# A change to a kernel

A Trainium2 kernel in Tile for eight cores. Each change is traced through the code before it is run; then its result is given, and at the end why.

## The inputs

From the reference program:

~~~python
D_MODEL = 1024
BATCH = 1
SEQ = 1024
DEPTH = 2
GRID_W = 64
CTX_LEN = 256
W_CONV = D_MODEL
W_LRU = D_MODEL
W_EVEN = W_CONV + W_LRU
N_LRU_HEADS = 8
LRU_HEAD_DIM = W_LRU // N_LRU_HEADS
CONV_WIDTH = 31
CONV_PAD = (15, 15)
SHORT_CONV_WIDTH = 4
SHORT_CONV_PAD = (2, 1)
LRU_C = 8.0
W_POOL = 2 * D_MODEL
POOL_WINDOWS = (2, 4, 8, 16)
N_POOL_GROUPS = len(POOL_WINDOWS)
POOL_GROUP_DIM = W_POOL // N_POOL_GROUPS
N_EVEN = (DEPTH + 1) // 2
N_ODD = DEPTH // 2
RMS_EPS = 1e-6
LN_EPS = 1e-5
kernel_name = "hybrid_conv_rglru_pool_prefix_dit"
_drawn_inputs = setup_float32
def setup_float32(seed: int = 0) -> dict:
    key = jax.random.key(0)
    ks = jax.random.split(key, 32)
    f32 = jnp.float32
    def nrm(k, shape, s):
        return s * jax.random.normal(k, shape, f32)
    ua = jax.random.uniform(ks[20], (N_EVEN, 2, W_LRU), f32, 0.9, 0.999)
    pa = ua ** (1.0 / LRU_C)
    lam = jnp.log(pa) - jnp.log1p(-pa)
    return {
        "x": nrm(ks[0], (BATCH, SEQ, D_MODEL), 1.0),
        "c": nrm(ks[1], (BATCH, D_MODEL), 1.0),
        "ctx": nrm(ks[2], (BATCH, CTX_LEN, D_MODEL), 1.0),
        "c_ctx": nrm(ks[3], (D_MODEL,), 1.0),
        "norm_g": 1.0 + nrm(ks[4], (DEPTH, D_MODEL), 0.1),
        "mod_w": nrm(ks[5], (DEPTH, D_MODEL, 3 * D_MODEL), 0.5 * D_MODEL ** -0.5),
        "mod_b": nrm(ks[6], (DEPTH, 3 * D_MODEL), 0.02),
        "ev_w_in": nrm(ks[7], (N_EVEN, D_MODEL, 3 * W_CONV + 2 * W_LRU), D_MODEL ** -0.5),
        "ev_conv_w": nrm(ks[8], (N_EVEN, CONV_WIDTH, W_CONV), CONV_WIDTH ** -0.5),
        "ev_conv_b": nrm(ks[9], (N_EVEN, W_CONV), 0.02),
        "ev_ln_g": 1.0 + nrm(ks[10], (N_EVEN, W_CONV), 0.1),
        "ev_ln_b": nrm(ks[11], (N_EVEN, W_CONV), 0.02),
        "ev_sconv_w": nrm(ks[12], (N_EVEN, SHORT_CONV_WIDTH, W_LRU), SHORT_CONV_WIDTH ** -0.5),
        "ev_sconv_b": nrm(ks[13], (N_EVEN, W_LRU), 0.02),
        "ev_w_r": nrm(ks[14], (N_EVEN, 2, N_LRU_HEADS, LRU_HEAD_DIM, LRU_HEAD_DIM), LRU_HEAD_DIM ** -0.5),
        "ev_b_r": nrm(ks[15], (N_EVEN, 2, W_LRU), 0.02),
        "ev_w_i": nrm(ks[16], (N_EVEN, 2, N_LRU_HEADS, LRU_HEAD_DIM, LRU_HEAD_DIM), LRU_HEAD_DIM ** -0.5),
        "ev_b_i": nrm(ks[17], (N_EVEN, 2, W_LRU), 0.02),
        "ev_lam": lam,
        "ev_w_out": nrm(ks[18], (N_EVEN, W_EVEN, D_MODEL), W_EVEN ** -0.5),
        "od_w_in": nrm(ks[21], (N_ODD, D_MODEL, 2 * W_POOL), D_MODEL ** -0.5),
        "od_w_grp": nrm(ks[22], (N_ODD, N_POOL_GROUPS, POOL_GROUP_DIM, POOL_GROUP_DIM), POOL_GROUP_DIM ** -0.5),
        "od_scale": 1.0 + nrm(ks[23], (N_ODD, W_POOL), 0.1),
        "od_w_out": nrm(ks[24], (N_ODD, W_POOL, D_MODEL), W_POOL ** -0.5),
        "final_g": 1.0 + nrm(ks[25], (D_MODEL,), 0.1),
    }
def setup_float32(seed=0):
    import zlib
    import numpy as np
    out = dict(_drawn_inputs(seed))
    spreads = {}
    factors = {'ctx': 9.584,
     'ev_conv_b': 8.0,
     'ev_ln_g': 6.256,
     'ev_ln_b': 32.485,
     'ev_b_r': 51.438,
     'ev_b_i': 25.016,
     'od_scale': 3.492}
    for name, (base, spread) in spreads.items():
        noise = np.random.default_rng([zlib.crc32(name.encode()), seed]).standard_normal(out[name].shape)
        drawn = base * np.exp(spread * noise) if base else spread * noise
        out[name] = __import__('jax').numpy.asarray(drawn.astype(out[name].dtype))
    for name, factor in factors.items():
        out[name] = (out[name] * factor).astype(out[name].dtype)
    return out
def setup_inputs():
    return {k: jnp.asarray(v).astype(jnp.bfloat16) for k, v in setup_float32(0).items()}
~~~

## The kernel

This version passes the check below. Lines that stand in the diff are not repeated here, as marked.

~~~python
import numpy as np
import ml_dtypes
from concourse import mybir
import concourse.bass as bass
from concourse.libnrt import PhysicalAddress, logical_to_physical_core_id
from concourse.kernels.custom_comms.operand import get_peer_info
BF = mybir.dt.bfloat16
F = mybir.dt.float32
AF = mybir.ActivationFunctionType
OP = mybir.AluOpType
ALL = ("core_a", "core_b", "hbm")
GROUPS = [list(range(8))]
def input_shard_spec():
    return {
        "x": (None, ALL, None),
        "ctx": (None, ALL, None),
        "mod_w": (None, None, ALL),
        "mod_b": (None, ALL),
        "ev_conv_w": (None, None, ALL),
        "ev_conv_b": (None, ALL),
        "ev_sconv_w": (None, None, ALL),
        "ev_sconv_b": (None, ALL),
        "ev_w_r": (None, None, ALL, None, None),
        "ev_w_i": (None, None, ALL, None, None),
        "ev_b_r": (None, None, ALL),
        "ev_b_i": (None, None, ALL),
        "ev_lam": (None, None, ALL),
    }
def _constants():
    ident = np.zeros((128, 144), np.float32)
    ident[np.arange(128), 8 + np.arange(128)] = 1.0
    mask = np.zeros((128, 32), np.float32)
    mask[np.arange(128), np.arange(128) % 32] = 1.0
    early = np.concatenate([ident, mask], axis=1)
    pools = []
    for w in (2, 4, 8, 16):
        m = np.zeros((128, 128), np.float32)
        for t in range(128):
            r, s = divmod(t, 64)
            lo, hi = max(s - w // 2, 0), min(s + w // 2, 64)
            m[r * 64 + lo:r * 64 + hi, t] += 1.0 / (hi - lo)
            m[t, t] -= 1.0
        pools.append(m)
    late = np.concatenate(pools, axis=1)
    return early.astype(ml_dtypes.bfloat16), late.astype(ml_dtypes.bfloat16)
def kernel(tc, ins, outs):
    engines = {mybir.EngineType.PE, mybir.EngineType.Activation, mybir.EngineType.DVE,
               mybir.EngineType.Pool, mybir.EngineType.SP}
    with tc.manual_schedule(engines=engines):
        _emit(tc, ins, outs)
def _emit(tc, ins, outs):
    nc = tc.nc
    V, S, P, T, Q = nc.vector, nc.scalar, nc.gpsimd, nc.tensor, nc.sync
    out = outs[0]
    ins = {k: v[tuple(slice(None) for _ in v.shape)] for k, v in ins.items()}
    early_np, late_np = _constants()
    early_d = nc.inline_tensor(early_np, name="c_early")
    late_d = nc.inline_tensor(late_np, name="c_late")
    sb = tc.sbuf_pool(name="sb", bufs=1)
    pool = sb.__enter__()
    se = tc.sbuf_pool(name="se", bufs=1)
    cur = [se.__enter__()]
    def keep(shape, dt, name, tag=None):
        return pool.tile(shape, dt, name=name, tag=tag or name)
    def tile(shape, dt, name, tag=None):
        return cur[0].tile(shape, dt, name=name, tag=tag or name)
    DEP = mybir.DependencyInfo(mybir.DependencyClass.Sync, mybir.DependencyReason.DATA)
    def after(inst, marker):
        tc.add_manual_dep(inst.ins, marker.ins.name, DEP, reason="DMA queue order")
        return inst
    modv = [keep([128, 8, 6], F, "modv%d" % l) for l in range(2)]
    hT = tile([128, 8, 8, 128], BF, "hT")
    hcT = tile([128, 8, 256], BF, "hcT")
    ucT = keep([128, 8, 128], BF, "ucT")
    ybT = keep([128, 8, 128], BF, "ybT")
    sgaT = keep([128, 8, 128], BF, "sgaT")
    coll = tc.collective(replica_groups=GROUPS, sems=10,
                         shared_outs=[t[:] for t in (modv[0], modv[1], hT, hcT, ucT, ybT, sgaT)])
    cc = coll.__enter__()
    sems = list(cc.sems)
    def gather(dst, src, pat):
        sem = sems.pop(0)
        inc = cc.remote_dma_broadcast_einops(dst, src, remote_sem=sem, repeat=pat)
        cc.wait_inc(sem, inc, acquire=[dst])
    def alltoall(dst, src, pat):
        sem = sems.pop(0)
        inc = cc.remote_dma_broadcast_einops(dst, src, remote_sem=sem, rearrange=pat)
        cc.wait_inc(sem, inc, acquire=[dst])
    psum = tc.psum_pool(name="ps", bufs=1)
    pp = psum.__enter__()
    def bank2(name, dt=F):
        return pp.tile([128, 1024 if dt == F else 2048], dt, name=name, tag="A", bufs=2)
    def bank1(name, dt=F):
        return pp.tile([128, 512 if dt == F else 1024], dt, name=name, tag="B", bufs=4)
    rows_e = keep([16, 128], BF, "rows_e")
    rows_f = keep([22, 128], BF, "rows_f")
    cst = keep([128, 176], BF, "cst")
    ident = cst[:, 8:136]
# ... lines 99 to 111 stand in the diff
    P.dma_start(out=cwr[:], in_=ins["ev_conv_w"][0])
    rows_l = keep([12, 128], BF, "rows_l")
    P.dma_start(out=rows_l[0:1, :], in_=ins["ev_conv_b"])
    P.dma_start(out=rows_l[1:5, :], in_=ins["ev_sconv_w"][0])
    P.dma_start(out=rows_l[5:6, :], in_=ins["ev_sconv_b"])
    P.dma_start(out=rows_l[6:8, :], in_=ins["ev_b_r"][0])
    P.dma_start(out=rows_l[8:10, :], in_=ins["ev_b_i"][0])
    P.dma_start(out=rows_l[10:12, :], in_=ins["ev_lam"][0])
    pid = nc.sync.partition_id()
    VA, VG, GA, XB, GB = range(5)
    win = tile([128, 5, 8, 128], BF, "win")
    def load_win(b):
        return Q.dma_start(
            out=win[:, b],
            in_=ins["ev_w_in"][0][:, bass.ds(pid * 128 + b * 1024, 128)].rearrange("(k p) c -> p k c", p=128))
    load_win(XB)
    Q.dma_start(out=ct[:], in_=ins["ctx"][0])
    eps_t = keep([128, 2], F, "eps_t")
    V.memset(eps_t[:, 0:1], 1e-6)
    V.memset(eps_t[:, 1:2], 1e-5)
    ones = keep([128, 128], BF, "ones")
    V.memset(ones[:], 1.0 / 1024)
    one1 = keep([128, 128], BF, "one1")
    V.memset(one1[:], 1.0)
    xbp = tile([128, 1028], BF, "xbp")
    xcp = tile([128, 260], BF, "xcp")
    V.memset(xbp[:, 0:2], 0.0)
    V.memset(xbp[:, 1026:1028], 0.0)
    V.memset(xcp[:, 0:2], 0.0)
    V.memset(xcp[:, 258:260], 0.0)
    Xg = tile([128, 4, 264], BF, "Xg")
    V.memset(Xg[:, :, 0:4], 0.0)
    V.memset(Xg[:, :, 260:264], 0.0)
    pe_ = bank1("ps_rows_e", BF)
    T.transpose(pe_[:, 0:16], rows_e[:], ident[0:16, 0:16])
    scv = tile([128, 8, 2], BF, "scv")
    S.activation(scv[:].rearrange("p k v -> p v k"), pe_[:, 0:16].rearrange("p (v k) -> p v k", v=2), AF.Silu)
    pf_ = bank1("ps_rows_f", BF)
    T.transpose(pf_[:, 0:22], rows_f[:], ident[0:22, 0:22])
    ve = keep([128, 22], F, "ve")
    V.tensor_copy(ve[:], pf_[:, 0:22])
    g_n = ve[:, 0:16].rearrange("p (l k) -> p l k", l=2)
    mb = ve[:, 16:22].rearrange("p (l j) -> p l j", l=2)
    def mod_mine(l, mw):
        ps = bank1("ps_mod%d" % l)
        for j in range(3):
            for k in range(8):
                T.matmul(ps[:, 2 * j:2 * j + 2], lhsT=mw[:, k, j * 128:(j + 1) * 128], rhs=scv[:, k, :],
                         start=(k == 0), stop=(k == 7))
        mine = keep([128, 6], F, "modm%d" % l)
        mk = V.tensor_tensor(out=mine[:].rearrange("p (j v) -> p j v", v=2),
                             in0=ps[:, 0:6].rearrange("p (j v) -> p j v", v=2),
                             in1=mb[:, l].unsqueeze(2).broadcast_to([128, 3, 2]), op=OP.add)
        gather(modv[l][:], mine[:], "R p f -> S p R f")
        return mk
    def mod_all(l):
        mv = modv[l][:].rearrange("p r (j v) -> p (r j) v", v=2)
        sc = keep([128, 8, 2], F, "mods%d" % l)
# ... lines 170 to 180 stand in the diff
    rx = rstd_of(ssx[:], 1024, 0, "rx")
    xn = tile([128, 1024], BF, "xn", "t1")
# ... lines 183 to 205 stand in the diff
            mk = S.activation(o, i_, AF.Identity, scale=sc0[:, k, 0:1], bias=mv0[:, k, 0:1])
            gather(hT[:, k - 1:k + 1], hmine[:, k - 1:k + 1], "R p k f -> S p k R f")
# ... lines 208 to 236 stand in the diff
    pmat = keep([128, 4, 128], BF, "pmat")
    Q.dma_start(out=pmat[:].rearrange("p a b -> p (a b)"), in_=late_d[:, :])
    odu = keep([128, 4, 8, 512], BF, "odu")
    for g in range(4):
        for h in range(2):
# ... lines 242 to 247 stand in the diff
    for g in range(4):
        for i in range(4):
            T.matmul(wps[32 * i:32 * i + 32, g * 34:(g + 1) * 34], lhsT=cwr[:, 32 * g:32 * g + 32],
                     rhs=cst[0:31, 8 + i - 3:8 + i - 3 + 34], start=True, stop=True, tile_position=(0, 32 * i))
    vl = keep([128, 12], F, "vl")
# ... lines 253 to 283 stand in the diff
        for g in range(2):
            c0 = 32 * (2 * b + g)
            for i in range(4):
                T.matmul(pss[b][32 * i:32 * i + 32, g * 256:(g + 1) * 256].rearrange("p (r n) -> p r n", r=8),
                         lhsT=win[:, blk, k, c0:c0 + 32], rhs=hT[:, k, :, 32 * i:32 * i + 32],
                         start=(k == 0 and g == 0), stop=(k == 7), tile_position=(0, 32 * i), skip_group_check=True)
    for kp in range(4):
        for k in (2 * kp, 2 * kp + 1):
# ... lines 292 to 301 stand in the diff
        if h == 0:
# ... lines 303 to 309 stand in the diff
    for h in range(2):
        for k in range(4):
            T.matmul(ps_u[:, h * 512:(h + 1) * 512], lhsT=sdiag[:, k], rhs=xbp[:, k + 512 * h:k + 512 * h + 512],
                     start=(k == 0), stop=(k == 3))
# ... lines 314 to 321 stand in the diff
    m_ = [tile([128, 1280], F, "m%d" % d) for d in range(2)]
    rt = [tile([128, 1280], BF, "rt%d" % d) for d in range(2)]
    def gate_x(d, wi):
        px = bank2("ps_g%d%d" % (d, wi))
        for h in range(2):
            T.matmul(px[:, h * 512:(h + 1) * 512], lhsT=wri[:, wi, d],
                     rhs=u[:, 256 + h * 512:256 + (h + 1) * 512], start=True, stop=True)
        S.activation((tr, ti)[wi][d][:, 256:1280], px[:], AF.Tanh, scale=0.5,
                     bias=bhalf[:, 2 * wi + d:2 * wi + d + 1])
    def gate_c(wi):
        pc = bank1("ps_gc%d" % wi)
        for d in range(2):
            T.matmul(pc[:, d * 256:d * 256 + 256], lhsT=wri[:, wi, d], rhs=u[:, 0:256], start=True, stop=True)
        for d in range(2):
# ... lines 336 to 354 stand in the diff
    for k in range(4):
        T.matmul(ps_uc[:, 0:256], lhsT=sdiag[:, k], rhs=xcp[:, k:k + 256], start=(k == 0), stop=(k == 3))
# ... lines 357 to 387 stand in the diff
            s = 15 + 4 * q - j + 3
            for g in range(4):
# ... lines 390 to 503 stand in the diff
    sl_ = tc.sbuf_pool(name="sl", bufs=1, reuse_waits="tile")
    cur[0] = sl_.__enter__()
    odg = tile([128, 4, 8, 512], BF, "odg")
    wgrp = tile([128, 4, 4, 512], BF, "wgrp")
    odout = tile([128, 16, 1024], BF, "odout")
    def load_out(q):
        stream(odout[:, 2 * q:2 * q + 2], ins["od_w_out"][0, q * 256:(q + 1) * 256, :])
    for g in range(4):
        for h in range(2):
            stream(odg[:, g, 4 * h:4 * h + 4], ins["od_w_in"][0, 512 * h:512 * h + 512, 2048 + g * 512:2048 + (g + 1) * 512])
        stream(wgrp[:, g], ins["od_w_grp"][0, g])
        if g >= 1:
            load_out(2 * g - 2)
            load_out(2 * g - 1)
    load_out(6)
    load_out(7)
    psum2 = tc.psum_pool(name="ps2", bufs=1, reuse_waits="tile")
    pq = psum2.__enter__()
# ... lines 522 to 536 stand in the diff
        V.tensor_copy(us[g][:], ps[:])
    def st_pool(g):
        ps = bk("ps_d%d" % g)
        for c in range(4):
            T.matmul(ps[:, c * 128:(c + 1) * 128], lhsT=us[g][:, c * 128:(c + 1) * 128], rhs=pmat[:, g],
                     start=True, stop=True)
        dts[g] = tile([128, 4, 128], BF, "dt%d" % g)
        V.tensor_copy(dts[g][:].rearrange("p a b -> p (a b)"), ps[:])
    def st_g(g):
        ps = zin(1, g)
        sgs[g] = tile([128, 512], BF, "sg%d" % g)
        S.activation(sgs[g][:], ps[:], AF.Silu)
    def st_grp(g):
        ps = bk("ps_y%d" % g)
        for k in range(4):
# ... lines 552 to 567 stand in the diff
                T.matmul(ps_f[:, h * 512:(h + 1) * 512], lhsT=yts[g][:, c], rhs=odout[:, 4 * g + c, h * 512:(h + 1) * 512],
                         start=(g == 0 and c == 0), stop=(g == 3 and c == 3), skip_group_check=True)
# ... lines 570 to 598 stand in the diff
    def lanes(src, dst):
        peer = get_peer_info(src, dst)
# ... lines 601 to 607 stand in the diff
            others = [(q, *lanes(core_of(arm, q), arm.pa)) for q in range(1, 8)]
            close = [o for o in others if o[0] < 4]
# ... lines 610 to 625 stand in the diff
    coll2.__exit__(None, None, None)
    psum2.__exit__(None, None, None)
    sl_.__exit__(None, None, None)
    sb.__exit__(None, None, None)
~~~

## The check

Each version is built for the chip and then run in the instruction-level simulator with its race detector on. The run must end, and the outputs must be finite and agree with the reference within bounds. A version can fail by a data race, a semaphore race, a deadlock, NaN or inf, wrong values, a read of memory that it has not written, or a refusal by the build. The simulator fills memory that was never written with NaN and refuses most reads of bytes that still belong to an earlier tile. Tile gives a tile its slot at its first write; tiles of one tag take their slots in the order in which the code first writes them, while other ready work may be reordered; a deadlock over slots is found when the kernel is built.

## Change 1, to the kernel above

~~~diff
--- before.py
+++ after.py
@@ -99,13 +99,15 @@
     xt = keep([128, 1024], BF, "xt")
     mw0 = tile([128, 8, 384], BF, "mw0", "mw")
     ct = tile([32, 1024], BF, "ct")
+    def load_mw0(eng, h):
+        eng.dma_start(out=mw0[:, 4 * h:4 * h + 4],
+                      in_=ins["mod_w"][0, 512 * h:512 * h + 512].rearrange("(k p) c -> p k c", p=128))
     Q.dma_start(out=rows_e[0:8, :], in_=ins["c"].rearrange("o (k p) -> (o k) p", p=128))
-    S.dma_start(out=xt[:], in_=ins["x"][0])
+    load_mw0(S, 0)
     Q.dma_start(out=rows_e[8:16, :], in_=ins["c_ctx"].rearrange("(k p) -> k p", p=128))
     S.dma_start(out=cst[:], in_=early_d[:, :])
-    for h in range(2):
-        Q.dma_start(out=mw0[:, 4 * h:4 * h + 4],
-                    in_=ins["mod_w"][0, 512 * h:512 * h + 512].rearrange("(k p) c -> p k c", p=128))
+    load_mw0(Q, 1)
+    S.dma_start(out=xt[:], in_=ins["x"][0])
     Q.dma_start(out=rows_f[0:16, :], in_=ins["norm_g"].rearrange("l (k p) -> (l k) p", p=128))
     Q.dma_start(out=rows_f[16:22, :], in_=ins["mod_b"].rearrange("l (k p) -> (l k) p", p=128))
     cwr = tile([31, 128], BF, "cwr")
@@ -170,11 +172,14 @@
         V.scalar_tensor_tensor(out=sc[:], in0=mv[:, 8:16], scalar=1.0,
                                in1=g_n[:, l].unsqueeze(2).broadcast_to([128, 8, 2]), op0=OP.add, op1=OP.mult)
         return mv, sc
+    warm = keep([128, 1], F, "warm")
+    def preload(func):
+        S.activation(warm[:], eps_t[:, 0:1], func)
     def rstd_of(ssq, n, eps, name, parts=128):
         r = keep([128, 1], F, name)
-        S.activation(r[0:parts], ssq, AF.Sqrt, scale=1.0 / n, bias=eps_t[0:parts, eps:eps + 1])
-        V.reciprocal(r[0:parts], r[0:parts])
+        S.activation(r[0:parts], ssq, AF.Abs_reciprocal_sqrt, scale=1.0 / n, bias=eps_t[0:parts, eps:eps + 1])
         return r
+    preload(AF.Abs_reciprocal_sqrt)
     junk = keep([128, 1024], BF, "junk")
     ssx = tile([128, 1], F, "ssx")
     S.activation(junk[:], xt[:], AF.Square, accum_out=ssx[:])
@@ -183,23 +188,26 @@
     V.tensor_scalar(out=xn[:], in0=xt[:], scalar1=rx[:], scalar2=None, op0=OP.mult)
     mk = mod_mine(0, mw0)
     after(load_win(VG), mk)
-    xps = bank1("xps", BF)
-    for k in range(8):
-        T.transpose(xps[:, k * 128:(k + 1) * 128], xn[:, k * 128:(k + 1) * 128], ident)
+    xps = [bank1("xps%d" % b, BF) for b in range(2)]
+    for k in range(8):
+        T.transpose(xps[k % 2][:, (k // 2) * 128:(k // 2 + 1) * 128], xn[:, k * 128:(k + 1) * 128], ident)
     junk2 = tile([32, 1024], BF, "junk2", "t0")
     ssc = tile([32, 1], F, "ssc")
     S.activation(junk2[:], ct[:], AF.Square, accum_out=ssc[:])
     rc = rstd_of(ssc[:], 1024, 0, "rc", 32)
     cn = tile([32, 1024], BF, "cn", "t2")
     V.tensor_scalar(out=cn[:], in0=ct[:], scalar1=rc[0:32], scalar2=None, op0=OP.mult)
-    cps = bank1("cps", BF)
-    for k in range(8):
-        T.transpose(cps[:, k * 32:(k + 1) * 32], cn[:, k * 128:(k + 1) * 128], ident[0:32, 0:32])
+    cps = [bank1("cps%d" % b, BF) for b in range(2)]
+    for k in range(8):
+        T.transpose(cps[k % 2][:, (k // 2) * 32:(k // 2 + 1) * 32], cn[:, k * 128:(k + 1) * 128], ident[0:32, 0:32])
+    ps_w = bank2("ps_w")
+    for j in range(8):
+        T.matmul(ps_w[:, 0:512], lhsT=ident, rhs=xt[:, 0:512], start=True, stop=True)
     mv0, sc0 = mod_all(0)
     hmine = tile([128, 8, 128], BF, "hmine", "t3")
     for k in range(8):
         o = hmine[:, k].rearrange("p (i n) -> p i n", i=4)
-        i_ = xps[:, k * 128:(k + 1) * 128].rearrange("p (n i) -> p i n", i=4)
+        i_ = xps[k % 2][:, (k // 2) * 128:(k // 2 + 1) * 128].rearrange("p (n i) -> p i n", i=4)
         if k % 2 == 0:
             V.tensor_scalar(out=o, in0=i_, scalar1=sc0[:, k, 0:1], scalar2=mv0[:, k, 0:1], op0=OP.mult, op1=OP.add)
         else:
@@ -208,29 +216,33 @@
     after(load_win(VA), mk)
     cmine = tile([128, 8, 32], BF, "cmine")
     for k in range(8):
-        i_ = cps[:, k * 32:(k + 1) * 32]
+        i_ = cps[k % 2][:, (k // 2) * 32:(k // 2 + 1) * 32]
         if k % 2 == 0:
             V.tensor_scalar(out=cmine[:, k], in0=i_, scalar1=sc0[:, k, 1:2], scalar2=mv0[:, k, 1:2], op0=OP.mult, op1=OP.add)
         else:
-            S.activation(cmine[:, k], i_, AF.Identity, scale=sc0[:, k, 1:2], bias=mv0[:, k, 1:2])
+            mk = S.activation(cmine[:, k], i_, AF.Identity, scale=sc0[:, k, 1:2], bias=mv0[:, k, 1:2])
     gather(hcT[:].rearrange("p k (r f) -> p k r f", r=8), cmine[:], "R p k f -> S p k R f")
     wri = tile([128, 2, 2, 128], BF, "wri")
     Q.dma_start(out=wri[:, 0], in_=ins["ev_w_r"][0, :, 0].rearrange("k i j -> i k j"))
     Q.dma_start(out=wri[:, 1], in_=ins["ev_w_i"][0, :, 0].rearrange("k i j -> i k j"))
-    load_win(GB)
-    load_win(GA)
+    after(load_win(GB), mk)
     mw1 = tile([128, 8, 384], BF, "mw1", "mw")
     Q.dma_start(out=mw1[:], in_=ins["mod_w"][1].rearrange("(k p) c -> p k c", p=128))
+    load_win(GA)
     rows_m = keep([32, 128], BF, "rows_m")
     Q.dma_start(out=rows_m[0:8, :], in_=ins["ev_ln_g"].rearrange("o (k p) -> (o k) p", p=128))
     Q.dma_start(out=rows_m[8:16, :], in_=ins["ev_ln_b"].rearrange("o (k p) -> (o k) p", p=128))
     Q.dma_start(out=rows_m[16:32, :], in_=ins["od_scale"].rearrange("o (k p) -> (o k) p", p=128))
     flow = []
     def stream(dst, src):
-        d = Q.dma_start(out=dst, in_=src.rearrange("(k p) c -> p k c", p=128))
-        if len(flow) >= 2:
-            after(d, flow[-2])
-        flow.append(d)
+        rows = src.shape[0] // 2
+        for j in range(2):
+            n = rows // 128
+            d = Q.dma_start(out=dst[:, n * j:n * j + n],
+                            in_=src[rows * j:rows * j + rows].rearrange("(k p) c -> p k c", p=128))
+            if len(flow) >= 4:
+                after(d, flow[-4])
+            flow.append(d)
     wout = keep([128, 16, 1024], BF, "wout")
     for q in range(8):
         stream(wout[:, 2 * q:2 * q + 2], ins["ev_w_out"][0, q * 256:(q + 1) * 256, :])
@@ -242,6 +254,17 @@
             stream(odu[:, g, 4 * h:4 * h + 4], ins["od_w_in"][0, 512 * h:512 * h + 512, g * 512:(g + 1) * 512])
     fgb = keep([128, 1024], BF, "fgb")
     Q.dma_start(out=fgb[:], in_=ins["final_g"].unsqueeze(0).broadcast_to([128, 1024]))
+    def gate_diag(mv, name, eng):
+        gb_ = keep([128, 8], BF, "gb" + name)
+        eng.tensor_copy(gb_[:], mv[:, 16:24, 0])
+        dg = keep([128, 8, 128], BF, "dg" + name, "dg")
+        eng.tensor_tensor(out=dg[:], in0=ident.unsqueeze(1).broadcast_to([128, 8, 128]),
+                          in1=gb_[:].unsqueeze(2).broadcast_to([128, 8, 128]), op=OP.mult)
+        return dg
+    def gate_mm(ps, dg):
+        for k in range(8):
+            T.matmul(ps[:, k * 128:(k + 1) * 128], lhsT=one1[:], rhs=dg[:, k], start=True, stop=True)
+    dg0 = gate_diag(mv0, "0", V)
     pl_ = bank1("ps_rows_l", BF)
     T.transpose(pl_[:, 0:12], rows_l[:], ident[0:12, 0:12])
     wps = bank1("wps")
@@ -253,31 +276,29 @@
     V.tensor_copy(vl[:], pl_[:, 0:12])
     conv_b = vl[:, 0:1]
     sconv_b = vl[:, 5:6]
+    kc = tile([128, 2], F, "kc")
+    S.activation(kc[:], vl[:, 10:12], AF.Softplus, scale=-1.0)
+    preload(AF.Exp)
     sdiag = tile([128, 4, 128], BF, "sdiag")
     for k in range(4):
         V.tensor_scalar(out=sdiag[:, k], in0=ident, scalar1=vl[:, 1 + k:2 + k], scalar2=None, op0=OP.mult)
-    kc = tile([128, 2], F, "kc")
-    S.activation(kc[:], vl[:, 10:12], AF.Softplus, scale=-1.0)
     khalf = tile([128, 2], F, "khalf")
     V.tensor_scalar(out=khalf[:], in0=kc[:], scalar1=-4.0, scalar2=None, op0=OP.mult)
     khalfn = tile([128, 2], F, "khalfn")
     V.tensor_scalar(out=khalfn[:], in0=kc[:], scalar1=4.0, scalar2=None, op0=OP.mult)
     bhalf = tile([128, 4], F, "bhalf")
     V.tensor_scalar(out=bhalf[:], in0=vl[:, 6:10], scalar1=0.5, scalar2=None, op0=OP.mult)
-    warm = keep([128, 1], F, "warm")
-    S.activation(warm[:], kc[:, 0:1], AF.Tanh)
     wsh = tile([128, 4, 34], BF, "wsh")
     V.tensor_scalar(out=wsh[:].rearrange("p a b -> p (a b)"), in0=wps[:, 0:136], scalar1=0.5, scalar2=None, op0=OP.mult)
     cB = tile([128, 4, 34, 32], BF, "cB")
-    def build_cB(g):
+    for g in range(4):
         V.tensor_tensor(out=cB[:, g], in0=cst[:, 144:176].unsqueeze(1).broadcast_to([128, 34, 32]),
                         in1=wsh[:, g].unsqueeze(2).broadcast_to([128, 34, 32]), op=OP.mult)
-    build_cB(0)
-    build_cB(1)
-    build_cB(2)
     def hrows(k, h):
         return hT[:, k, 4 * h:4 * h + 4].rearrange("p r f -> p (r f)")
     ps_xb = bank2("ps_xb")
+    ps_g0 = bank2("ps_g0")
+    gr0 = keep([128, 1024], BF, "gr0")
     pvg = [bank1("ps_vg%d" % b) for b in range(2)]
     pva = [bank1("ps_va%d" % b) for b in range(2)]
     def gated(pss, blk, k, b):
@@ -292,10 +313,10 @@
             for h in range(2):
                 T.matmul(ps_xb[:, h * 512:(h + 1) * 512], lhsT=win[:, XB, k], rhs=hrows(k, h),
                          start=(k == 0), stop=(k == 7))
-        if kp < 3:
-            for k in (2 * kp, 2 * kp + 1):
-                for b in range(2):
-                    gated(pvg, VG, k, b)
+        if kp == 0:
+            gate_mm(ps_g0, dg0)
+            for h in range(2):
+                S.copy(gr0[:, 512 * h:512 * h + 512], ps_g0[:, 512 * h:512 * h + 512])
     for h in range(2):
         o = xbp[:, 2 + 512 * h:2 + 512 * (h + 1)].rearrange("p (r n i) -> p r i n", r=4, i=4)
         i_ = ps_xb[:, 512 * h:512 * (h + 1)].rearrange("p (r i n) -> p r i n", r=4, i=4)
@@ -303,7 +324,7 @@
             V.tensor_copy(o, i_)
         else:
             S.copy(o, i_)
-    for k in (6, 7):
+    for k in range(4):
         for b in range(2):
             gated(pvg, VG, k, b)
     ps_u = bank2("ps_u")
@@ -314,8 +335,9 @@
     u = tile([128, 1280], BF, "u")
     V.tensor_scalar(out=u[:, 256:768], in0=ps_u[:, 0:512], scalar1=sconv_b, scalar2=None, op0=OP.add)
     S.activation(u[:, 768:1280], ps_u[:, 512:1024], AF.Identity, bias=sconv_b)
-    for k in range(8):
-        gated(pva, VA, k, 0)
+    for k in range(4, 8):
+        for b in range(2):
+            gated(pvg, VG, k, b)
     tr = [tile([128, 1280], F, "tr%d" % d) for d in range(2)]
     ti = [tile([128, 1280], BF, "ti%d" % d) for d in range(2)]
     a_ = [tile([128, 1280], F, "a%d" % d) for d in range(2)]
@@ -336,19 +358,23 @@
             S.activation((tr, ti)[wi][d][:, 0:256], pc[:, d * 256:d * 256 + 256], AF.Tanh, scale=0.5,
                          bias=bhalf[:, 2 * wi + d:2 * wi + d + 1])
     sg = tile([128, 1024], BF, "sg", "t6")
-    def conf_gate(b):
-        sl = slice(512 * b, 512 * b + 512)
-        S.activation(sg[:, sl], pvg[b][:], AF.Tanh, scale=0.5)
-        V.scalar_tensor_tensor(out=Xg[:, 2 * b:2 * b + 2, 4:260], in0=sg[:, sl].rearrange("p (g n) -> p g n", g=2),
+    def conf_tanh(b):
+        S.activation(sg[:, 512 * b:512 * b + 512], pvg[b][:], AF.Tanh, scale=0.5)
+    def conf_mul(b):
+        V.scalar_tensor_tensor(out=Xg[:, 2 * b:2 * b + 2, 4:260],
+                               in0=sg[:, 512 * b:512 * b + 512].rearrange("p (g n) -> p g n", g=2),
                                scalar=1.0, in1=pva[b][:].rearrange("p (g n) -> p g n", g=2), op0=OP.add, op1=OP.mult)
     gate_x(0, 0)
     gate_x(1, 0)
-    conf_gate(0)
+    conf_tanh(0)
+    conf_tanh(1)
+    for k in range(8):
+        gated(pva, VA, k, 0)
+    conf_mul(0)
     ps_xc = bank1("ps_xc")
     for k in range(8):
         T.matmul(ps_xc[:, 0:256], lhsT=win[:, XB, k], rhs=hcT[:, k], start=(k == 0), stop=(k == 7))
     V.tensor_copy(xcp[:, 2:258], ps_xc[:, 0:256])
-    build_cB(3)
     gate_x(0, 1)
     gate_x(1, 1)
     ps_uc = bank1("ps_uc")
@@ -357,31 +383,31 @@
     V.tensor_scalar(out=u[:, 0:256], in0=ps_uc[:, 0:256], scalar1=sconv_b, scalar2=None, op0=OP.add)
     for k in range(8):
         gated(pva, VA, k, 1)
-    conf_gate(1)
+    conf_mul(1)
     gate_c(0)
     gate_c(1)
-    for d in range(2):
-        S.activation(a_[d][:], tr[d][:], AF.Exp, scale=khalf[:, d:d + 1], bias=khalf[:, d:d + 1])
-        P.tensor_tensor(out=m_[d][:], in0=a_[d][:], in1=a_[d][:], op=OP.mult)
-        S.activation(tr[d][:], tr[d][:], AF.Tanh, scale=khalfn[:, d:d + 1], bias=khalfn[:, d:d + 1])
-        V.scalar_tensor_tensor(out=ti[d][:], in0=ti[d][:], scalar=1.0, in1=u[:], op0=OP.add, op1=OP.mult)
-    for d in range(2):
-        V.scalar_tensor_tensor(out=m_[d][:], in0=m_[d][:], scalar=1.0, in1=tr[d][:], op0=OP.add, op1=OP.mult)
-        S.activation(rt[d][:], m_[d][:], AF.Sqrt, scale=0.25)
-    def zblock(blk, name):
-        ps = bank2("ps_" + name)
+    mod_mine(1, mw1)
+    def zhalf(ps, blk, h):
         for k in range(8):
-            for h in range(2):
-                T.matmul(ps[:, h * 512:(h + 1) * 512], lhsT=win[:, blk, k], rhs=hrows(k, h),
-                         start=(k == 0), stop=(k == 7))
-        return ps
+            T.matmul(ps[:, h * 512:(h + 1) * 512], lhsT=win[:, blk, k], rhs=hrows(k, h),
+                     start=(k == 0), stop=(k == 7))
     def zsilu(ps, name, tag):
         o = tile([128, 1024], BF, name, tag)
         for h in range(2):
             S.activation(o[:, 512 * h:512 * h + 512].rearrange("p (r n i) -> p r i n", r=4, i=4),
                          ps[:, 512 * h:512 * h + 512].rearrange("p (r i n) -> p r i n", r=4, i=4), AF.Silu)
         return o
+    for d in range(2):
+        S.activation(a_[d][:], tr[d][:], AF.Exp, scale=khalf[:, d:d + 1], bias=khalf[:, d:d + 1])
+        P.tensor_tensor(out=m_[d][:], in0=a_[d][:], in1=a_[d][:], op=OP.mult)
+        S.activation(tr[d][:], tr[d][:], AF.Tanh, scale=khalfn[:, d:d + 1], bias=khalfn[:, d:d + 1])
+        V.scalar_tensor_tensor(out=ti[d][:], in0=ti[d][:], scalar=1.0, in1=u[:], op0=OP.add, op1=OP.mult)
+    def lru_sqrt(d):
+        V.scalar_tensor_tensor(out=m_[d][:], in0=m_[d][:], scalar=1.0, in1=tr[d][:], op0=OP.add, op1=OP.mult)
+        S.activation(rt[d][:], m_[d][:], AF.Sqrt, scale=0.25)
+    ps_gb = bank2("ps_gb")
     ps_cv = bank2("ps_cv")
+    zhalf(ps_gb, GB, 0)
     for j in range(4):
         qs = [q for q in range(-6, 7) if -3 <= 15 + 4 * q - j <= 30]
         for q in qs:
@@ -390,114 +416,107 @@
                 T.matmul(ps_cv[32 * g:32 * g + 32, j * 256:(j + 1) * 256], lhsT=cB[:, g, s],
                          rhs=Xg[:, g, 4 + q:4 + q + 256], start=(q == qs[0]), stop=(q == qs[-1]),
                          tile_position=(0, 32 * g))
-    mod_mine(1, mw1)
-    ps_gb = zblock(GB, "sgb")
+    zhalf(ps_gb, GB, 1)
+    lru_sqrt(0)
     uc = tile([128, 1024], BF, "uc", "t1")
-    S.activation(uc[:].rearrange("p (n j) -> p j n", j=4), ps_cv[:].rearrange("p (j n) -> p j n", j=4),
-                 AF.Identity, bias=conv_b)
+    V.tensor_scalar(out=uc[:].rearrange("p (n j) -> p j n", j=4), in0=ps_cv[:].rearrange("p (j n) -> p j n", j=4),
+                    scalar1=conv_b, scalar2=None, op0=OP.add)
     alltoall(ucT[:], uc[:].rearrange("p (s f) -> p s f", s=8), "R p S f -> S p R f")
-    sgb = zsilu(ps_gb, "sgb", "t2")
-    ps_ga = zblock(GA, "sga")
+    lru_sqrt(1)
+    mv1, sc1 = mod_all(1)
+    ps_ga = bank2("ps_ga")
+    for h in range(2):
+        zhalf(ps_ga, GA, h)
     pm_ = bank1("ps_rows_m", BF)
     T.transpose(pm_[:, 0:32], rows_m[:], ident[0:32, 0:32])
+    V.tensor_tensor(out=rt[0][:], in0=rt[0][:], in1=ti[0][:], op=OP.mult)
+    hs = [tile([128, 1280], BF, "hd%d" % d, "tr%d" % d) for d in range(2)]
+    V.tensor_tensor_scan(out=hs[0][:], data0=a_[0][:], data1=rt[0][:], initial=0.0, op0=OP.mult, op1=OP.add)
+    vm = keep([128, 32], F, "vm")
+    V.tensor_copy(vm[:], pm_[:, 0:32])
+    usq = tile([128, 8, 128], BF, "usq", "ti0")
+    P.tensor_tensor(out=usq[:], in0=ucT[:], in1=ucT[:], op=OP.mult)
+    ps_st = bank1("ps_st")
+    for k in range(8):
+        T.matmul(ps_st[:, 0:128], lhsT=ones[:], rhs=ucT[:, k], start=(k == 0), stop=(k == 7))
+    for k in range(8):
+        T.matmul(ps_st[:, 128:256], lhsT=ones[:], rhs=usq[:, k], start=(k == 0), stop=(k == 7))
+    mean = tile([128, 128], F, "mean")
+    V.tensor_copy(mean[:], ps_st[:, 0:128])
+    mnb = tile([128, 128], BF, "mnb")
+    V.tensor_copy(mnb[:], ps_st[:, 0:128])
+    var = tile([128, 128], F, "var")
+    V.tensor_tensor(out=var[:], in0=mean[:], in1=mean[:], op=OP.mult)
+    V.tensor_tensor(out=var[:], in0=ps_st[:, 128:256], in1=var[:], op=OP.subtract)
+    V.tensor_scalar(out=var[:], in0=var[:], scalar1=0.0, scalar2=None, op0=OP.max)
+    rsb = tile([128, 128], BF, "rsb")
+    preload(AF.Abs_reciprocal_sqrt)
+    S.activation(rsb[:], var[:], AF.Abs_reciprocal_sqrt, bias=eps_t[:, 1:2])
+    preload(AF.Silu)
+    un = tile([128, 8, 128], BF, "un", "ti1")
+    V.tensor_tensor(out=un[:], in0=ucT[:], in1=mnb[:].unsqueeze(1).broadcast_to([128, 8, 128]), op=OP.subtract)
+    yaT = tile([128, 8, 128], BF, "yaT")
+    for h in range(2):
+        ks = slice(4 * h, 4 * h + 4)
+        V.tensor_tensor(out=un[:, ks], in0=un[:, ks], in1=rsb[:].unsqueeze(1).broadcast_to([128, 4, 128]), op=OP.mult)
     sga = zsilu(ps_ga, "sga", "t3")
     alltoall(sgaT[:], sga[:].rearrange("p (s f) -> p s f", s=8), "R p S f -> S p R f")
-    hs = []
-    for d in range(2):
-        a, bx = a_[d], rt[d]
-        V.tensor_tensor(out=bx[:], in0=rt[d][:], in1=ti[d][:], op=OP.mult)
-        hd = tile([128, 1280], BF, "hd%d" % d, "tr%d" % d)
-        if d == 0:
-            V.tensor_tensor_scan(out=hd[:], data0=a[:], data1=bx[:], initial=0.0, op0=OP.mult, op1=OP.add)
-        else:
-            hc = tile([128, 256], F, "hc")
-            V.tensor_tensor_scan(out=hc[:, ::-1], data0=a[:, 255::-1], data1=bx[:, 255::-1], initial=0.0,
-                                 op0=OP.mult, op1=OP.add)
-            V.tensor_tensor_scan(out=hd[:, 1279:255:-1], data0=a[:, 1279:255:-1], data1=bx[:, 1279:255:-1],
-                                 initial=hc[:, 0:1], op0=OP.mult, op1=OP.add)
-        hs.append(hd)
+    for k in range(8):
+        S.activation(yaT[:, k], un[:, k], AF.Silu, scale=vm[:, k:k + 1], bias=vm[:, 8 + k:9 + k])
+    sgb = zsilu(ps_gb, "sgb", "t2")
+    bx1 = rt[1]
+    V.tensor_tensor(out=bx1[:], in0=rt[1][:], in1=ti[1][:], op=OP.mult)
+    hc = tile([128, 256], F, "hc")
+    V.tensor_tensor_scan(out=hc[:, ::-1], data0=a_[1][:, 255::-1], data1=bx1[:, 255::-1], initial=0.0,
+                         op0=OP.mult, op1=OP.add)
+    V.tensor_tensor_scan(out=hs[1][:, 1279:255:-1], data0=a_[1][:, 1279:255:-1], data1=bx1[:, 1279:255:-1],
+                         initial=hc[:, 0:1], op0=OP.mult, op1=OP.add)
     yb = tile([128, 1024], BF, "yb", "t0")
     V.tensor_tensor(out=yb[:], in0=hs[0][:, 256:1280], in1=hs[1][:, 256:1280], op=OP.add)
     V.tensor_tensor(out=yb[:], in0=yb[:], in1=sgb[:], op=OP.mult)
     alltoall(ybT[:], yb[:].rearrange("p (s f) -> p s f", s=8), "R p S f -> S p R f")
-    usq = tile([128, 8, 128], BF, "usq", "ti0")
-    V.tensor_tensor(out=usq[:], in0=ucT[:], in1=ucT[:], op=OP.mult)
-    ps_st = bank1("ps_st")
-    for k in range(8):
-        T.matmul(ps_st[:, 0:128], lhsT=ones[:], rhs=ucT[:, k], start=(k == 0), stop=(k == 7))
-    for k in range(8):
-        T.matmul(ps_st[:, 128:256], lhsT=ones[:], rhs=usq[:, k], start=(k == 0), stop=(k == 7))
-    st = tile([128, 256], F, "st")
-    V.tensor_copy(st[:], ps_st[:, 0:256])
-    var = tile([128, 128], F, "var")
-    V.tensor_tensor(out=var[:], in0=st[:, 0:128], in1=st[:, 0:128], op=OP.mult)
-    V.tensor_tensor(out=var[:], in0=st[:, 128:256], in1=var[:], op=OP.subtract)
-    V.tensor_scalar(out=var[:], in0=var[:], scalar1=0.0, scalar2=None, op0=OP.max)
-    S.activation(var[:], var[:], AF.Sqrt, bias=eps_t[:, 1:2])
-    un = tile([128, 8, 128], BF, "un", "ti1")
-    V.tensor_tensor(out=un[:], in0=ucT[:], in1=st[:, 0:128].unsqueeze(1).broadcast_to([128, 8, 128]), op=OP.subtract)
-    V.reciprocal(var[:], var[:])
-    rsb = tile([128, 128], BF, "rsb")
-    V.tensor_copy(rsb[:], var[:])
-    vm = keep([128, 32], F, "vm")
-    V.tensor_copy(vm[:], pm_[:, 0:32])
-    yaT = tile([128, 8, 128], BF, "yaT")
-    for h in range(2):
-        ks = slice(4 * h, 4 * h + 4)
-        V.tensor_tensor(out=un[:, ks], in0=un[:, ks], in1=rsb[:].unsqueeze(1).broadcast_to([128, 4, 128]), op=OP.mult)
-        for k in range(4 * h, 4 * h + 4):
-            V.tensor_scalar(out=un[:, k], in0=un[:, k], scalar1=vm[:, k:k + 1], scalar2=vm[:, 8 + k:9 + k],
-                            op0=OP.mult, op1=OP.add)
-        S.activation(yaT[:, ks], un[:, ks], AF.Silu)
     for h in range(2):
         ks = slice(4 * h, 4 * h + 4)
         V.tensor_tensor(out=yaT[:, ks], in0=yaT[:, ks], in1=sgaT[:, ks], op=OP.mult)
-    def gate_rows(mv, name):
-        dg = tile([128, 8, 128], BF, "dg" + name, "dg")
+    ps_o = bank2("ps_o")
+    def oproj(h, src, k0, first):
         for k in range(8):
-            V.tensor_scalar(out=dg[:, k], in0=ident, scalar1=mv[:, 16 + k, 0:1], scalar2=None, op0=OP.mult)
-        g = keep([128, 1024], BF, "gr" + name)
-        for h in range(2):
-            ps = bank1("ps_gr%s%d" % (name, h))
-            for k in range(4):
-                T.matmul(ps[:, k * 128:(k + 1) * 128], lhsT=one1[:], rhs=dg[:, 4 * h + k], start=True, stop=True)
-            V.tensor_copy(g[:, 512 * h:512 * h + 512], ps[:])
-        return g
-    ps_o = bank2("ps_o")
-    for h in range(2):
-        for k in range(8):
-            T.matmul(ps_o[:, h * 512:(h + 1) * 512], lhsT=ybT[:, k], rhs=wout[:, 8 + k, h * 512:(h + 1) * 512],
-                     start=(k == 0), stop=False)
-    mv1, sc1 = mod_all(1)
-    gr0 = gate_rows(mv0, "0")
-    gr1 = gate_rows(mv1, "1")
-    for h in range(2):
-        for k in range(8):
-            T.matmul(ps_o[:, h * 512:(h + 1) * 512], lhsT=yaT[:, k], rhs=wout[:, k, h * 512:(h + 1) * 512],
-                     start=False, stop=(k == 7))
+            T.matmul(ps_o[:, h * 512:(h + 1) * 512], lhsT=src[:, k], rhs=wout[:, k0 + k, h * 512:(h + 1) * 512],
+                     start=(first and k == 0), stop=(not first and k == 7))
+    for h in range(2):
+        oproj(h, yaT, 0, True)
+    for h in range(2):
+        oproj(h, ybT, 8, False)
+    preload(AF.Abs_reciprocal_sqrt)
     x1 = keep([128, 1024], F, "x1")
+    x1b = tile([128, 1024], BF, "x1b", "t2")
+    xd = tile([128, 1024], BF, "xd", "t6")
     ss1 = keep([128, 2], F, "ss1")
-    def residual(ps, gr, base, dst, ss):
-        for h in range(2):
-            sl = slice(h * 512, (h + 1) * 512)
-            V.tensor_tensor(out=dst[:, sl], in0=ps[:, sl], in1=gr[:, sl], op=OP.mult)
-            V.tensor_tensor(out=dst[:, sl], in0=dst[:, sl], in1=base[:, sl], op=OP.add)
-            S.activation(junk[:, sl], dst[:, sl], AF.Square, accum_out=ss[:, h:h + 1])
-        V.tensor_tensor(out=ss[:, 0:1], in0=ss[:, 0:1], in1=ss[:, 1:2], op=OP.add)
-    residual(ps_o, gr0, xt, x1, ss1)
+    for h in range(2):
+        sl = slice(h * 512, (h + 1) * 512)
+        V.tensor_tensor(out=xd[:, sl], in0=ps_o[:, sl], in1=gr0[:, sl], op=OP.mult)
+        V.tensor_tensor(out=x1b[:, sl], in0=xd[:, sl], in1=xt[:, sl], op=OP.add)
+        S.activation(junk[:, sl], x1b[:, sl], AF.Square, accum_out=ss1[:, h:h + 1])
+    V.tensor_tensor(out=ss1[:, 0:1], in0=ss1[:, 0:1], in1=ss1[:, 1:2], op=OP.add)
     r1 = rstd_of(ss1[:, 0:1], 1024, 0, "r1")
-    x1n = keep([128, 1024], BF, "x1n")
-    V.tensor_scalar(out=x1n[:], in0=x1[:], scalar1=r1[:], scalar2=None, op0=OP.mult)
+    dgr = keep([128, 128], BF, "dgr")
+    V.tensor_scalar(out=dgr[:], in0=ident, scalar1=r1[:], scalar2=None, op0=OP.mult)
     h1T = keep([128, 8, 128], BF, "h1T")
-    ps_h = bank1("ps_h", BF)
-    for k in range(8):
-        T.transpose(ps_h[:, k * 128:(k + 1) * 128], x1n[:, k * 128:(k + 1) * 128], ident)
-        if k % 2 == 0:
-            V.tensor_scalar(out=h1T[:, k], in0=ps_h[:, k * 128:(k + 1) * 128], scalar1=sc1[:, k, 0:1],
-                            scalar2=mv1[:, k, 0:1], op0=OP.mult, op1=OP.add)
+    ps_h = [bank1("ps_h%d" % b) for b in range(2)]
+    ko = (0, 4, 1, 5, 2, 6, 3, 7)
+    for k in ko:
+        T.matmul(ps_h[k // 4][:, (k % 4) * 128:(k % 4 + 1) * 128], lhsT=x1b[:, k * 128:(k + 1) * 128], rhs=dgr[:],
+                 start=True, stop=True)
+    for k in ko:
+        i_ = ps_h[k // 4][:, (k % 4) * 128:(k % 4 + 1) * 128]
+        if k < 4:
+            V.tensor_scalar(out=h1T[:, k], in0=i_, scalar1=sc1[:, k, 0:1], scalar2=mv1[:, k, 0:1],
+                            op0=OP.mult, op1=OP.add)
         else:
-            S.activation(h1T[:, k], ps_h[:, k * 128:(k + 1) * 128], AF.Identity, scale=sc1[:, k, 0:1],
-                         bias=mv1[:, k, 0:1])
+            S.activation(h1T[:, k], i_, AF.Identity, scale=sc1[:, k, 0:1], bias=mv1[:, k, 0:1])
+    preload(AF.Silu)
+    P.tensor_tensor(out=x1[:], in0=xd[:], in1=xt[:], op=OP.add)
+    dg1 = gate_diag(mv1, "1", P)
     coll.__exit__(None, None, None)
     psum.__exit__(None, None, None)
     se.__exit__(None, None, None)
@@ -522,15 +541,15 @@
     def bk(name, dt=F):
         return pq.tile([128, 512 if dt == F else 1024], dt, name=name, tag="C", bufs=6)
     fin = keep([128, 8, 1024], BF, "fin", "wout")
-    coll2 = tc.collective(replica_groups=GROUPS, shared_outs=[fin[:]], sems=3)
+    coll2 = tc.collective(replica_groups=GROUPS, shared_outs=[fin[:]], sems=4)
     cf = coll2.__enter__()
     ps_f = pq.tile([128, 1024], F, name="ps_f", tag="O", bufs=1)
     def zin(h, g):
         ps = bk("ps_z%d%d" % (h, g))
-        for k in range(8):
-            T.matmul(ps[:], lhsT=h1T[:, k], rhs=(odu, odg)[h][:, g, k], start=(k == 0), stop=(k == 7))
+        for n, k in enumerate(ko):
+            T.matmul(ps[:], lhsT=h1T[:, k], rhs=(odu, odg)[h][:, g, k], start=(n == 0), stop=(n == 7))
         return ps
-    us, dts, sgs, yts = {}, {}, {}, {}
+    us, dts, sgs, yts, ys = {}, {}, {}, {}, {}
     def st_u(g):
         ps = zin(0, g)
         us[g] = tile([128, 512], BF, "ug%d" % g)
@@ -552,16 +571,14 @@
             T.matmul(ps[:], lhsT=dts[g][:, k], rhs=wgrp[:, g, k], start=(k == 0), stop=(k == 3))
         y = tile([128, 512], BF, "y%d" % g)
         V.tensor_tensor(out=y[:], in0=ps[:], in1=sgs[g][:], op=OP.mult)
+        ys[g] = y
+    def st_tr(g):
         pt = bk("ps_yt%d" % g, BF)
         for c in range(4):
-            T.transpose(pt[:, c * 128:(c + 1) * 128], y[:, c * 128:(c + 1) * 128], ident)
+            T.transpose(pt[:, c * 128:(c + 1) * 128], ys[g][:, c * 128:(c + 1) * 128], ident)
         yts[g] = tile([128, 4, 128], BF, "yt%d" % g)
-        for c in range(4):
-            sc_ = vm[:, 16 + 4 * g + c:17 + 4 * g + c]
-            if c % 2 == 0:
-                V.tensor_scalar(out=yts[g][:, c], in0=pt[:, c * 128:(c + 1) * 128], scalar1=sc_, scalar2=None, op0=OP.mult)
-            else:
-                S.activation(yts[g][:, c], pt[:, c * 128:(c + 1) * 128], AF.Copy, scale=sc_)
+        V.tensor_tensor(out=yts[g][:], in0=pt[:, 0:512].rearrange("p (c t) -> p c t", c=4),
+                        in1=vm[:, 16 + 4 * g:20 + 4 * g].unsqueeze(2).broadcast_to([128, 4, 128]), op=OP.mult)
     def st_out(g):
         for h in range(2):
             for c in range(4):
@@ -570,29 +587,48 @@
     st_u(0)
     st_u(1)
     st_pool(0)
-    st_g(0)
     st_u(2)
     st_pool(1)
-    st_grp(0)
-    st_g(1)
     st_u(3)
     st_pool(2)
+    st_g(0)
+    st_pool(3)
+    st_grp(0)
+    gr1 = keep([128, 1024], BF, "gr1")
+    for h in range(2):
+        ps = bk("ps_gr1%d" % h)
+        for k in range(4):
+            T.matmul(ps[:, k * 128:(k + 1) * 128], lhsT=one1[:], rhs=dg1[:, 4 * h + k], start=True, stop=True)
+        S.copy(gr1[:, 512 * h:512 * h + 512], ps[:])
+    st_g(1)
+    st_tr(0)
     st_grp(1)
     st_out(0)
     st_g(2)
-    st_pool(3)
+    st_tr(1)
     st_grp(2)
     st_out(1)
     st_g(3)
+    st_tr(2)
     st_grp(3)
     st_out(2)
+    st_tr(3)
     st_out(3)
+    preload(AF.Abs_reciprocal_sqrt)
     x2 = tile([128, 1024], F, "x2")
+    xg = tile([128, 1024], F, "xg")
     ss2 = tile([128, 2], F, "ss2")
-    residual(ps_f, gr1, x1, x2, ss2)
+    for h in range(2):
+        sl = slice(h * 512, (h + 1) * 512)
+        V.tensor_tensor(out=x2[:, sl], in0=ps_f[:, sl], in1=gr1[:, sl], op=OP.mult)
+        V.tensor_tensor(out=x2[:, sl], in0=x2[:, sl], in1=x1[:, sl], op=OP.add)
+        S.activation(junk[:, sl], x2[:, sl], AF.Square, accum_out=ss2[:, h:h + 1])
+        V.tensor_tensor(out=xg[:, sl], in0=x2[:, sl], in1=fgb[:, sl], op=OP.mult)
+    V.tensor_tensor(out=ss2[:, 0:1], in0=ss2[:, 0:1], in1=ss2[:, 1:2], op=OP.add)
     r2 = rstd_of(ss2[:, 0:1], 1024, 0, "r2")
     ot = tile([128, 1024], BF, "ot")
-    V.scalar_tensor_tensor(out=ot[:], in0=x2[:], scalar=r2[:], in1=fgb[:], op0=OP.mult, op1=OP.mult)
+    S.activation(ot[:, 0:512], xg[:, 0:512], AF.Copy, scale=r2[:])
+    V.tensor_scalar(out=ot[:, 512:1024], in0=xg[:, 512:1024], scalar1=r2[:], scalar2=None, op0=OP.mult)
     def core_of(arm, r):
         return PhysicalAddress.from_phys(
             logical_to_physical_core_id(arm.logical - arm.logical % 8 + r, arm.node_id_4), node_id=arm.node_id_4)
@@ -601,7 +637,7 @@
         return peer, bin(peer.peer_dma_mask).count("1")
     def store(q, t, c0, c1):
         nc.sync.dma_start(out=out[0, q * 128:(q + 1) * 128, c0:c1], in_=t)
-    near, far0, far1 = cf.sems
+    sib, near, far0, far1 = cf.sems
     for arm in tc.SwitchCoreId([mybir.EngineType.Pool, mybir.EngineType.SP]):
         r = arm.logical % 8
         if r == 0:
@@ -610,16 +646,17 @@
             cross = [o for o in others if o[0] >= 4]
             store(0, ot[:], 0, 1024)
             cf.wait_entry_barrier(synchronizes=[fin[:]])
-            cf.wait_inc(near, sum(o[2] for o in close), acquire=[fin[:, 0:4]])
-            for o in close:
-                store(o[0], fin[:, o[0]], 0, 1024)
+            for qs, sem in (((1,), sib), ((2, 3), near)):
+                cf.wait_inc(sem, sum(o[2] for o in close if o[0] in qs), acquire=[fin[:, qs[0]:qs[-1] + 1]])
+                for q in qs:
+                    store(q, fin[:, q], 0, 1024)
             for h, sem in enumerate((far0, far1)):
                 cf.wait_inc(sem, sum(o[2] for o in cross), acquire=[fin[:, 4:8, 512 * h:512 * h + 512]])
                 for o in cross:
                     store(o[0], fin[:, o[0], 512 * h:512 * h + 512], 512 * h, 512 * h + 512)
         else:
             peer, _ = lanes(arm.pa, core_of(arm, 0))
-            parts = [(near, 0, 1024)] if r < 4 else [(far0, 0, 512), (far1, 512, 1024)]
+            parts = [(sib if r == 1 else near, 0, 1024)] if r < 4 else [(far0, 0, 512), (far1, 512, 1024)]
             for sem, c0, c1 in parts:
                 cf.remote_dma(fin[:, r, c0:c1], ot[:, c0:c1], remote_sem=sem, pid=peer.peer_pid,
                               routing_id=peer.peer_routing_id, dma_engine_mask=peer.peer_dma_mask)
~~~

### Trace

1. Hunks in diff order.
   - Load order: `mw0` halves go to S and Q; `xt` moves behind `cst`.
   - `rstd_of`: `Abs_reciprocal_sqrt` replaces Sqrt plus reciprocal; `preload` writes `warm`.
   - `xps`/`cps`: two banks each on tag B; `ps_w` is new on tag A.
   - `cmine` supplies `mk` for GB; `mw1` precedes GA; `stream` splits in halves.
   - `gate_diag`/`gate_mm`: `dg` (keep), `ps_g0`, `gr0`.
   - `Softplus` earlier; all four `cB` built at once; gated order changed; `conf_tanh`/`conf_mul` split.
   - `zhalf`, `lru_sqrt`, and the LayerNorm moved between the two scans; tags ti0, ti1, t2, t3, tr0, tr1.
   - `x1b`, `xd`, `dgr`, `ps_h` as two F banks; `dg1` on P.
   - Second half: `st_tr` split, `gr1` on tag C, `xg`, a fourth semaphore `sib`.

2. Loads. `load_mw0(S, 0)` fills `mw0[:, 0:4]` and `load_mw0(Q, 1)` fills `mw0[:, 4:8]`, so all eight k are written before `mod_mine(0, mw0)`. `warm` is now made before `rstd_of`, and its input `eps_t[:, 0:1]` has its memset earlier. Softplus still reads `vl[:, 10:12]` after `V.tensor_copy(vl[:], ...)`.

3. Tag B, four slots. The order is `pe_`, `pf_`, `ps_mod0`, `xps0`, `xps1`, `cps0`, `cps1`. `xps1` needs `pe_` freed (`scv` on S). `cps0` needs `pf_` freed (`ve` on V). `cps1` needs `ps_mod0` freed (`mine`, which V has before `cn`). Even k reads bank 0 on V and odd k reads bank 1 on S; k=7 lands at columns 384:512. Next come `pl_`, `wps`, `pvg0`, `pvg1`, `pva0`, `ps_xc`, `ps_uc`, `pva1`. `conf_tanh(0)` and `conf_tanh(1)` drain the pvg banks on S ahead of what follows, and `conf_mul(0)` drains `pva0`. No cycle in this tag.

4. Tag A, two slots. The order is `ps_w`, `ps_xb`, `ps_g0`, `ps_u`, the four `ps_g` tiles of `gate_x`, `ps_gb`, `ps_cv`, `ps_ga`, `ps_o`. `ps_w` has no reader, so its matmuls end it. `ps_g0` is copied out in the kp == 0 trip, ahead of the `xbp` copies on S. With `ps_gb` held, `ps_ga` needs `ps_cv` freed, which V does with `uc`. `ps_o` needs one of `ps_ga` or `ps_gb`; `sga` and `sgb` both precede it in the code. Closed, provided the V and S instructions in between can run.

5. `gate_mm`: for k=0, 4 and 7 the columns are 0:128, 512:640 and 896:1024. Each matmul is a complete start/stop group and nothing accumulates across them. As the Trainium skill's PSUM page has it, a `first_mm` matmul clears bits and not data in its bank, so neighbouring columns survive.

6. `stream`: for `wout`, rows = 128 and n = 1; for `odu` and `wgrp`, rows = 256 and n = 2. Halves j=0 and 1 cover 2 or 4 k-blocks exactly. `flow[-4]` names an earlier DMA.

7. SBUF tags of `se`, each with bufs=1. `hd0` on tr0: `tr[0]` is last read by V in `lru_sqrt(0)`, earlier. `hd1` on tr1: likewise after `lru_sqrt(1)`. `usq` on ti0: last read is `V.tensor_tensor(out=rt[0][:], in0=rt[0][:], in1=ti[0][:], ...)`, before the P write of `usq`.

8. Tag ti1. `ti = [tile([128, 1280], BF, "ti%d" % d) for d in range(2)]` gives `ti[1]` the tag "ti1", since the tag defaults to the name. `un = tile([128, 8, 128], BF, "un", "ti1")` is the second tile of that tag. Is every read of `ti[1]` ahead of the first write of `un`? The write is `V.tensor_tensor(out=un[:], in0=ucT[:], ...)`. In the new order `V.tensor_tensor(out=bx1[:], in0=rt[1][:], in1=ti[1][:], op=OP.mult)` stands after it, after both `un * rsb` multiplies on V. In the old code the loop over d did both `rt[d] * ti[d]` products before `un`. The removed loop therefore carried exactly this ordering.

9. What the machine does with it. The pool has one buffer, so the slot of ti1 is freed only when all accessors of `ti[1]` are done, `bx1` included. `un` cannot be written until then. Both instructions are on V, and `tc.manual_schedule(engines=engines)` lists DVE, Activation, PE, Pool and SP, so the V stream is taken in written order. V stops at `un` waiting for `bx1`, which is behind it in the same stream. Could the scheduler lift `bx1` over `un`? `bx1` depends only on `rt[1]` and `ti[1]`, so data would permit it; only the fixed order forbids it. On the reading that manual scheduling keeps the emitted order, the cycle is certain and the build finds it.

10. Remaining places. `x1b` on t2 follows `sgb`, last read by V in `yb`; `xd` on t6 follows `sg`, last read in `conf_mul(1)`; `yb` on t0 follows `junk2`; `dg1` follows the reads of `dg0`. All hold.

11. Space. The kept tiles add up to about 94,432 B. The `sl` tiles are 81,920 for `odg`, `wgrp` and `odout`, 20,480 for the five per-group sets, and 10,272 for `x2`, `xg`, `ss2` and `ot`, that is 112,672 B. The `sb` and `sl` tiles' 207,104 B is below about 208 KiB, which the SBUF page gives as usable. These tiles fit by about 5,700 B.

12. Semaphores. `coll` takes mod0, four hT pairs, hcT, uc, mod1, sga and yb, ten of ten. In `coll2`, `sib` is raised by r=1 only and `near` by r=2 and 3, matching the waits on (1,) and (2, 3).

13. Operands. The P compute instructions read SBUF only (`a_`, `mv1`, `ident`, `gb_`, `xd`, `xt`, `ucT`). The V subtraction of `ps_st` has one PSUM input. The Trainium skill does not say whether `Abs_reciprocal_sqrt` is accurate; it warns of `Rsqrt`.

14. Weighing. The ti1 inversion is met first, when slots are assigned at build, and follows from the printed order on one engine. The only escape is a scheduler that moves `bx1` ahead of `un`. The forecast is a deadlock over the slot of ti1.

Verdict before the run: it deadlocks (chance of passing: 10 in 100).

### Result

The version deadlocked.

~~~text
concourse.bass_interp.DeadlockException: Deadlock detected!
Tile un_985 (needed by I-986, InstTensorTensor from kernel.py::457) is waiting for a slot of tag 'ti1' of pool 'se' (bufs=1); all of that tag's slots are held by ti1_546.
If the tiles on a line above must be live at the same time, raise bufs= for their tag or give some of them another tag.
Core 0, ins I-988, InstTensorTensor from kernel.py::461 deadlocked waiting for instruction I-986, InstTensorTensor from kernel.py::457 to complete in instruction I-988
Core 0, ins I-989, InstTensorTensor from kernel.py::461 deadlocked waiting for instruction I-986, InstTensorTensor from kernel.py::457 to complete in instruction I-989
Core 0, ins I-989, InstTensorTensor from kernel.py::461 deadlocked waiting for instruction I-988, InstTensorTensor from kernel.py::461 to start in instruction I-989
Core 0, ins I-995, InstActivation from kernel.py::465 deadlocked waiting for instruction I-986, InstTensorTensor from kernel.py::457 to complete in instruction I-995
Core 0, ins I-995, InstActivation from kernel.py::465 deadlocked waiting for instruction I-988, InstTensorTensor from kernel.py::461 to complete in instruction I-995
Core 0, ins I-996, InstActivation from kernel.py::465 deadlocked waiting for instruction I-986, InstTensorTensor from kernel.py::457 to complete in instruction I-996
Core 0, ins I-996, InstActivation from kernel.py::465 deadlocked waiting for instruction I-988, InstTensorTensor from kernel.py::461 to complete in instruction I-996
Core 0, ins I-996, InstActivation from kernel.py::465 deadlocked waiting for instruction I-995, InstActivation from kernel.py::465 to start in instruction I-996
Core 0, ins I-997, InstActivation from kernel.py::465 dead
~~~

## Trying a fix

Steps 8 and 9 found it: `un_985`, written by I-986 (line 457), waits for `ti1_546`, whose last read forms `bx1`. I-988 and I-989 (line 461) and the `yaT` activations (line 465) wait behind it. Moving that read ahead needs no space.

~~~diff
--- before.py
+++ after.py
@@ -454,4 +454,6 @@
     S.activation(rsb[:], var[:], AF.Abs_reciprocal_sqrt, bias=eps_t[:, 1:2])
     preload(AF.Silu)
+    bx1 = rt[1]
+    V.tensor_tensor(out=bx1[:], in0=rt[1][:], in1=ti[1][:], op=OP.mult)
     un = tile([128, 8, 128], BF, "un", "ti1")
     V.tensor_tensor(out=un[:], in0=ucT[:], in1=mnb[:].unsqueeze(1).broadcast_to([128, 8, 128]), op=OP.subtract)
@@ -465,6 +467,4 @@
         S.activation(yaT[:, k], un[:, k], AF.Silu, scale=vm[:, k:k + 1], bias=vm[:, 8 + k:9 + k])
     sgb = zsilu(ps_gb, "sgb", "t2")
-    bx1 = rt[1]
-    V.tensor_tensor(out=bx1[:], in0=rt[1][:], in1=ti[1][:], op=OP.mult)
     hc = tile([128, 256], F, "hc")
     V.tensor_tensor_scan(out=hc[:, ::-1], data0=a_[1][:, 255::-1], data1=bx1[:, 255::-1], initial=0.0,
~~~

The product now precedes `un` on V and needs only `rt[1]` from `lru_sqrt(1)`, which S issues before `rsb`, so no new cycle arises. It works in place and the scans still follow it. No tile, tag or byte is added. The other reused tags have their last reads ahead. What remains is a fault hidden by the build failure, such as wrong values from the new bf16 residual or a race. Chance of passing: 84 in 100.

The patched version passed the check.

The pass confirms that reading `ti[1]` before the first write of `un` removes the cycle; the patched version was not run on a chip. It does not prove every hunk alone. The patch cures the fault and keeps the LayerNorm between the scans. It gives up part of the overlap: the subtraction into `un` now follows the `bx1` product on V, and so `rt[1]`. A tag of its own for `un`, 2048 bytes per partition, would leave that order free, but its space was not tested.

## Why change 1 failed

A slot is given at the newer tile's first write, as the check states, and is free only after the older tile's last access; the message shows `ti1_546` still holding it. With `bufs=1`, every access of the older tile on the engine of that write therefore has to stand ahead of it in that engine's order. Before the change, the loop `for d in range(2)` made both `rt[d] * ti[d]` products ahead of `un`, and that order protected the shared tag.

On a chip. The build stops while the instructions are being ordered, so no program exists and nothing reaches a chip.

The trace in hindsight. Step 8 decided the case by setting the write of `un` against a later read on the same tag, and step 9 closed the cycle on V; both hold.

Step 9 rested on a reading of `tc.manual_schedule` as keeping the emitted order, and asked "Could the scheduler lift `bx1` over `un`?". The result settles that nothing moved the multiply forward in time, and the patched version, which moves it in the code, passes.

Of the counts in steps 11 and 12, 94,432 and 112,672 bytes make 207,104 for `sb` and `sl`, and `coll` uses ten semaphores. Whether `Abs_reciprocal_sqrt` is accurate enough, left open in step 13, is settled for the simulator and these inputs by the patched version's pass.

To carry over. When a change reorders work over tiles that share a tag with `bufs=1`, list every access of the older tile and check that none stands after the newer tile's first write on the same in-order engine, or waits for that write through another engine. With more buffers the same must hold between a tile and at least one of the earlier tiles that hold all the slots. A loop over d that is split in two is a place to look.
